# A change to a kernel

A Trainium2 kernel in raw Bass. Each change is traced through the code before it is run; then its result is given, and at the end why.

## The inputs

From the reference program:

~~~python
D_MODEL = 2048
BATCH = 1
SEQ = 256
DEPTH = 2
MIX_WIDTH = D_MODEL
MLSTM_WIDTH = MIX_WIDTH // 2
MLSTM_HEADS = 4
MLSTM_DV = MLSTM_WIDTH // MLSTM_HEADS
MLSTM_DK = MLSTM_DV // 2
MLSTM_CHUNK = 64
POOL_WIDTH = MIX_WIDTH - MLSTM_WIDTH
POOL_WINDOWS = (2, 4, 8, 16)
POOL_GROUP = POOL_WIDTH // len(POOL_WINDOWS)
EVEN_SIZES = (MLSTM_HEADS * MLSTM_DK, MLSTM_HEADS * MLSTM_DK, MLSTM_WIDTH, MLSTM_WIDTH, MLSTM_HEADS, MLSTM_HEADS, POOL_WIDTH)
EVEN_IN = sum(EVEN_SIZES)
GLA_HEADS = 4
GLA_DK_TOTAL = D_MODEL // 2
GLA_DV_TOTAL = D_MODEL
GLA_DK = GLA_DK_TOTAL // GLA_HEADS
GLA_DV = GLA_DV_TOTAL // GLA_HEADS
GLA_GATE_RANK = 16
GLA_TAU = 16.0
GLA_CHUNK = 32
ODD_SIZES = (GLA_DK_TOTAL, GLA_DK_TOTAL, GLA_DV_TOTAL, GLA_DV_TOTAL, GLA_GATE_RANK)
ODD_IN = sum(ODD_SIZES)
PEER_KEYS = 128
PEER_EXPERTS = PEER_KEYS * PEER_KEYS
PEER_HEADS = 8
PEER_QDIM = 256
PEER_HALF = PEER_QDIM // 2
PEER_TOPK = 16
PEER_BLOCK = 128
N_EVEN = (DEPTH + 1) // 2
N_ODD = DEPTH // 2
def setup_inputs(seed: int = 0) -> dict:
    key = jax.random.key(seed)
    ks = jax.random.split(key, 21)
    f32 = jnp.float32
    def nrm(k, shape, std):
        return jax.random.normal(k, shape, f32) * std
    def gain(k, shape):
        return 1.0 + 0.02 * jax.random.normal(k, shape, f32)
    return {
        'x': jax.random.normal(ks[0], (BATCH, SEQ, D_MODEL), f32),
        'e_norm': gain(ks[1], (N_EVEN, D_MODEL)),
        'e_w_in': nrm(ks[2], (N_EVEN, D_MODEL, EVEN_IN), D_MODEL ** -0.5),
        'e_b_igate': nrm(ks[3], (N_EVEN, MLSTM_HEADS), 0.1),
        'e_b_fgate': 3.0 + nrm(ks[4], (N_EVEN, MLSTM_HEADS), 0.5),
        'e_head_gain': gain(ks[5], (N_EVEN, MLSTM_WIDTH)),
        'e_w_pool': nrm(ks[6], (N_EVEN, len(POOL_WINDOWS), POOL_GROUP, POOL_GROUP), POOL_GROUP ** -0.5),
        'e_pool_scale': gain(ks[7], (N_EVEN, POOL_WIDTH)),
        'e_w_out': nrm(ks[8], (N_EVEN, MIX_WIDTH, D_MODEL), MIX_WIDTH ** -0.5),
        'o_norm': gain(ks[9], (N_ODD, D_MODEL)),
        'o_w_in': nrm(ks[10], (N_ODD, D_MODEL, ODD_IN), D_MODEL ** -0.5),
        'o_w_gate': nrm(ks[11], (N_ODD, GLA_GATE_RANK, GLA_DK_TOTAL), GLA_GATE_RANK ** -0.5),
        'o_b_gate': nrm(ks[12], (N_ODD, GLA_DK_TOTAL), 0.1),
        'o_head_gain': gain(ks[13], (N_ODD, GLA_DV_TOTAL)),
        'o_w_out': nrm(ks[14], (N_ODD, GLA_DV_TOTAL, D_MODEL), GLA_DV_TOTAL ** -0.5),
        'f_norm': gain(ks[15], (DEPTH, D_MODEL)),
        'f_w_q': nrm(ks[16], (DEPTH, D_MODEL, PEER_HEADS * PEER_QDIM), D_MODEL ** -0.5),
        'f_sub_keys': nrm(ks[17], (DEPTH, PEER_HEADS, 2, PEER_KEYS, PEER_HALF), PEER_HALF ** -0.5),
        'f_u': nrm(ks[18], (DEPTH, PEER_EXPERTS, D_MODEL), D_MODEL ** -0.5),
        'f_v': nrm(ks[19], (DEPTH, PEER_EXPERTS, D_MODEL), PEER_HEADS ** -0.5),
        'final_norm': gain(ks[20], (D_MODEL,)),
    }
def setup_inputs(seed=0):
    import zlib
    import numpy as np
    out = dict(_drawn_inputs(seed))
    spreads = {}
    factors = {'e_b_igate': 200.0, 'o_head_gain': 28.488, 'final_norm': 23.652}
    for name, (base, spread) in spreads.items():
        noise = np.random.default_rng([zlib.crc32(name.encode()), seed]).standard_normal(out[name].shape)
        drawn = base * np.exp(spread * noise) if base else spread * noise
        out[name] = jnp.asarray(drawn.astype(out[name].dtype))
    for name, factor in factors.items():
        out[name] = (out[name] * factor).astype(out[name].dtype)
    return out
~~~

## The kernel

This version passes the check below. Parts that the changes do not touch are left out, as marked.

~~~python
from contextlib import ExitStack
import concourse.bass as bass
import numpy as np
from concourse import mybir
F32 = mybir.dt.float32
F32R = mybir.dt.float32r
BF16 = mybir.dt.bfloat16
U32 = mybir.dt.uint32
ALU = mybir.AluOpType
ACT = mybir.ActivationFunctionType
AX = mybir.AxisListType
P = 128
D = 2048
T = 256
TB = T // P
KB = D // P
# ... lines 17 to 25 left out
N_KEYS = 128
HEADS = 8
TOPK = 16
ITEMS = TB * HEADS
DIRECT = N_KEYS // 2
SC_TOKENS = 16
SC_TURNS = T // SC_TOKENS
# ... lines 33 to 38 stand in the diff
RING = 4
HELD = 3
NEG = -1e30
PHASES = [("qk", 0, 16), ("v", 0, 16), ("p", 0, 16), ("o", 0, 16), ("out", 0, 32), ("wq", 0, 32),
          ("u", 0, 256), ("vt", 0, 256),
          ("qk", 1, 32), ("r", 1, 32), ("v", 1, 32), ("out", 1, 32), ("wq", 1, 32),
          ("u", 1, 256), ("vt", 1, 256)]
SLAB0, _n = {}, 0
for _name, _layer, _k in PHASES:
    SLAB0[_name, _layer] = _n
# ... lines 49 to 57 left out
XT, HT = 0, 4096
# ... lines 59 to 66 left out
F_GAIN, F_SCALED, F_OUT = 8192, 10240, 12288
K_QS, K_TK, K_SC, K_KEYS = 20480, 20992, 24576, 30720
def decoder_kernel(nc, x_in, dense0, dense1, u0, u1, v_tab, keys, gains, last_gain, gates_in, w_pool, inv_count,
                   w_glow, w_gate, out):
    ctx = ExitStack()
    with ctx:
        def sb(name, shape, dt=F32):
            return ctx.enter_context(nc.sbuf_tensor(name, shape, dt))
        def S(name):
            return ctx.enter_context(nc.semaphore(name))
        spill = nc.dram_tensor("x_spill", (P, TB * D), F32).ap()
        big = sb("big", [P, 32768])
        act_hi_t = sb("act_hi_t", [P, KB, T], F32R)
        act_lo_t = sb("act_lo_t", [P, KB, T], F32R)
# ... lines 81 to 91 left out
        epst = sb("epst", [P, 1])
# ... lines 93 to 107 left out
        small = sb("small", [P, 16])
# ... lines 109 to 111 left out
        ps = ctx.enter_context(nc.psum_tensor("ps", [P, 8, 512], F32))
        s_x = [S(f"s_x{c}") for c in range(4)]
        s_landed = [S(f"s_landed{s}") for s in range(RING)]
        s_gain = S("s_gain")
        s_consts = S("s_consts")
        s_spill = S("s_spill")
        s_reload = S("s_reload")
# ... lines 119 to 121 left out
        s_lo = S("s_lo")
        s_used = S("s_used")
# ... lines 124 to 126 left out
        s_xadd = S("s_xadd")
# ... lines 128 to 135 left out
        s_scaled = S("s_scaled")
        s_last_gain = S("s_last_gain")
# ... lines 138 to 179 left out
        s_sc = S("s_sc")
# ... lines 181 to 187 left out
        s_hot2 = S("s_hot2")
        s_hot_free = S("s_hot_free")
        s_ones = S("s_ones")
        s_gelu = S("s_gelu")
        s_mix = S("s_mix")
# ... lines 193 to 198 stand in the diff
            a = big[:, o:o + n]
            return a if k is None else a.rearrange("p (k t) -> p k t", k=k)
        def pool_bank(j):
            return ps[:, (5, 6, 7, 2)[j // 2], T * (j % 2):T * (j % 2) + T]
        SCORES_AT, OUTPUTS_AT = (0, 1, 3, 5), (2, 4, 6, 7)
# ... lines 204 to 207 left out
        GLA_AT = 1
# ... lines 209 to 236 left out
        def xs(tb, c):
            return at(XT + D * tb + 512 * c, 512)
        def rows_added(k, n):
            return 8 * (k - 1) + n
        CHUNKS = KB // 2
        FILL = {("h", 0): 0, ("y", 0): 1, ("k", 0): 2, ("h", 1): 3, ("y", 1): 4, ("k", 1): 5}
        block = ctx.enter_context(nc.Block())
        @block.sync
        def _(sp):
            for c in range(4):
                sp.dma_start(at(XT + 1024 * c, 1024), x_in[:, c // 2, 1024 * (c % 2):1024 * (c % 2 + 1)]).then_inc(s_x[c], 16)
            sp.dma_start(gain[:, :], gains).then_inc(s_gain, 16)
            def load(slot, n, src, wait=True):
                if wait:
                    sp.wait_ge(s_used, n - (RING - 1))
# ... lines 252 to 282 left out
        def _(pool):
# ... lines 284 to 324 left out
            pool.memset(credit[:, :], 0.0).then_inc(s_g, 4)
            pool.wait_ge(s_g, 4)
            pool.memset(credit[:, :], 0.0).then_inc(s_sc, 1)
            pool.wait_ge(s_sc, 1)
            pool.memset(credit[:, :], 0.0).then_inc(s_sc_ps, 1)
            def whole(fill):
                for c in range(CHUNKS):
                    pool.wait_ge(s_alo, KB * fill + 2 * c + 2)
                    pool.tensor_tensor(at(HT + 512 * c, 512, 2), act_hi_t[:, 2 * c:2 * c + 2, :].bitcast(F32),
                                       act_lo_t[:, 2 * c:2 * c + 2, :].bitcast(F32), ALU.add).then_inc(s_h, 1)
# ... lines 335 to 343 left out
            for g in range(4):
# ... lines 345 to 348 left out
                pool.tensor_tensor(pt, src, pt, ALU.subtract).then_inc(s_mixed, 1)
            def exponents():
# ... lines 351 to 354 left out
                pool.tensor_tensor(at(O_QE, 2048).rearrange("p (g t) -> p g t", t=G_SUB), b3,
                                   b3[:, :, mid:mid + 1].broadcast_to([P, 128, G_SUB]), ALU.subtract).then_inc(s_karg, 1)
                for g in range(T // G_SUB):
                    s0, n = g // G_PER * P, G_SUB * (g % G_PER + 1)
                    ref = G_SUB * g + mid
                    if g == 2:
                        for o, t in ((O_QX, P), (O_KX, 0)):
                            pool.tensor_tensor(at(o, 1024, 8), b8[:, :, t:t + P],
                                               b8[:, :, P - 1:P].broadcast_to([P, 8, P]), ALU.subtract).then_inc(s_karg, 1)
                    if g >= KE_BUFS:
                        pool.wait_ge(s_att_ps, att_count(g - KE_BUFS))
                    pool.tensor_tensor(ke_buf(g)[:, :, 0:n], b8[:, :, s0:s0 + n],
                                       b8[:, :, ref:ref + 1].broadcast_to([P, 8, n]), ALU.subtract).then_inc(s_karg, 1)
            for layer in range(2):
                if layer == 1:
                    whole(FILL["h", 1])
                    exponents()
                pool.wait_ge(s_xadd, rows_added(2 * layer + 1, 8))
                for c in range(PIECES):
                    pool.wait_ge(s_used, SLAB0["wq", layer] + 3 * c + 1)
                    pool.dma_start(spill[:, PIECE * c:PIECE * (c + 1)], at(XT + PIECE * c, PIECE)).then_inc(s_spill, 16)
# ... lines 376 to 387 stand in the diff
                    pool.dma_start(big[0:G_RANK, O_WGATE:O_WGATE + 1024], w_gate).then_inc(s_consts, 16)
                    pool.dma_start(at(K_KEYS, 2048), keys[1]).then_inc(s_keys, 16)
        @block.scalar
        def _(act):
            pending = [None]
# ... lines 393 to 397 left out
            def hi(slot, n):
                act.wait_ge(s_landed[slot], (n // RING + 1) * 16 if isinstance(n, int) else (n - slot) * 4 + 16)
                act.activation(w_hi[:, slot, :], w_raw[:, slot, :], ACT.Copy).then_inc(s_hi, 1)
# ... lines 401 to 410 left out
            def stream(name, layer, nblocks, evac, after=None):
# ... lines 412 to 428 left out
                def last():
# ... lines 430 to 434 left out
            def block_to(name, layer, o, func=ACT.Copy, width=T, skip=0, scale=1.0, hi_part=None):
                n0 = SLAB0[name, layer]
                turnwise = [0]
                def evac(b):
# ... lines 439 to 445 left out
                    act.wait_ge(s_used, b * 2 + (n0 + 2))
                    act.activation(dst, bank(par, T), func, scale=scale).then_inc(s_evac, 1)
                return evac
            def v_groups(layer, ngroups, o, row):
                n0 = SLAB0["v", layer]
                for g in range(ngroups):
# ... lines 452 to 459 left out
                    def evac(g=g):
                        act.wait_ge(s_used, n0 + 8 * g + 8)
                        for tb in range(TB):
                            act.activation(at(o + row * tb + 512 * g, 512), bank(3 + 2 * (g % 2) + tb),
                                           ACT.Copy).then_inc(s_vevac, 1)
                    pending[0] = evac
            def square(k, n):
                tb, c = ROWS[k][n]
                if k == 0:
                    act.wait_ge(s_x[2 * tb + c // 2], 16)
                else:
                    act.wait_ge(s_xadd, rows_added(k, n + 1))
                i = 4 * tb + c
                act.activation(at(HT + 512 * i, 512), xs(tb, c), ACT.Square,
                               accum_out=ssq[:, i:i + 1]).then_inc(s_square, 1)
            def deviation(k, tb):
                act.wait_ge(s_msum, TB * k + tb + 1)
                act.activation(root[:, tb:tb + 1], msum[:, tb:tb + 1], ACT.Sqrt, bias=epst[:, 0:1],
                               scale=1.0 / D).then_inc(s_root, 1)
            def deviations(k, n0=0):
                for n in range(n0, FIRST_DONE[k]):
                    square(k, n)
                deviation(k, 0)
# ... lines 483 to 490 stand in the diff
                                   scale=gain[:, G_NORM[k] + j:G_NORM[k] + j + 1]).then_inc(s_ahi, 1)
            def norm(k, n0):
                hi(0, n0)
                hi(1, n0 + 1)
                turned_hi(k)
                hi(2, n0 + 2)
                hi(3, n0 + 3)
            def out_squares(layer):
# ... lines 499 to 504 stand in the diff
                deviations(k, 6)
            def next_two(name, layer, b):
                n = SLAB0[name, layer] + 2 * b + 4
                hi(n % RING, n)
                hi((n + 1) % RING, n + 1)
            def chunk_hi(c):
# ... lines 511 to 519 stand in the diff
                act.wait_ge(s_grow, 1)
                chain(act.activation(rows(2), rows(1), ACT.Exp, scale=-1.0))
                act.activation(rows(2), rows(2), ACT.Ln, bias=1.0).then_inc(s_grow_act, 1)
                act.wait_ge(s_rows, 1)
                act.activation(rows(5), rows(1), ACT.Exp, scale=-1.0).then_inc(s_floor, 1)
# ... lines 525 to 545 left out
                beside = {b: (lambda h=h: exponentials(h)) for h, b in enumerate(SCORES_AT)}
# ... lines 547 to 552 left out
                beside = {0: squares, 1: roots, 4: lambda: pooled(range(4)), 5: lambda: pooled(range(4, 8))}
# ... lines 554 to 559 left out
                act.wait_ge(s_used, SLAB0["out", 0] - 1)
                for c in range(CHUNKS // 2):
                    chunk_hi(c)
                evac(7)
                for h in range(M_HEADS):
                    act.wait_ge(s_y, h + 1)
                    chunk_hi(CHUNKS // 2 + h)
# ... lines 567 to 573 stand in the diff
                    act.activation(big[0:G_RANK, O_GLT:O_GLT + T], ps[0:G_RANK, 7, 0:T], ACT.Copy).then_inc(s_gl, 1)
                def o_root(h):
                    act.wait_ge(s_ssq_ps, 2 + h + 1)
                    act.activation(at(O_B + T * h, T), o_sum(h), ACT.Sqrt, bias=epst[:, 0:1],
                                   scale=1.0 / G_DV).then_inc(s_hstd, 1)
# ... lines 579 to 596 left out
                beside = {1: gl_copy, 5: decay_exp, 6: decay_ln, 13: q_exp}
# ... lines 598 to 609 left out
                def v_evac(g):
                    act.wait_ge(s_used, SLAB0["v", 1] + 8 * g + 8)
                    for tb in range(TB):
                        act.activation(at(O_V + 2048 * tb + 512 * g, 512), bank(V_BANKS[g % 2][tb]),
                                       ACT.Copy).then_inc(s_vevac, 1)
                def o_evac(h):
                    act.wait_ge(s_o_ps, h + 1)
                    act.activation(at(O_KE + 1024 * h, 1024), banks(O_BANK, 2), ACT.Square).then_inc(s_osq, 1)
                    act.activation(at(HT + 1024 * h, 1024), banks(O_BANK, 2), ACT.Copy).then_inc(s_o, 1)
                act.wait_ge(s_evac, BLOCK0["out", 1])
                for g in range(G_HEADS):
                    for q in range(8):
                        if g and q == 0:
                            v_evac(g - 1)
                        if g == G_HEADS - 1 and q == 6:
                            act.wait_ge(s_used, SLAB0["out", 1] - 2)
# ... lines 626 to 644 left out
            def experts(layer):
                norm(2 * layer + 1, SLAB0["wq", layer])
                qbase = SLAB0["wq", layer]
# ... lines 648 to 676 left out
                ubase = SLAB0["u", layer]
                def ge(b, par, first=False):
                    act.wait_ge(s_used, b * 2 + (ubase + 2))
                    dst = at(b * T, T) if isinstance(b, int) else big[:, bass.ds(b * T, T)]
                    act.activation(dst, bank(par, T), ACT.Gelu).then_inc(s_evac, 1)
                act.wait_ge(s_spill, 16 * PIECES * (layer + 1))
# ... lines 683 to 697 left out
                def inside(b, par):
                    act.wait_ge(s_used, b * 2 + (ubase + 2))
                    act.activation(bank(par, T), bank(par, T), ACT.Gelu).then_inc(s_gelu, 1)
                def weighted(i, s):
                    act.wait_ge(s_key1, i * 8 + (8 * (SC_TURNS * layer - SC_FIRST) + s + 1))
# ... lines 703 to 708 left out
                def halves(n, k):
                    act.wait_ge(s_hot_free, n * 2 + (SC_TURNS * 8 * layer + 2))
                    act.wait_ge(s_g, n + (SC_TURNS * 4 * layer + 3))
                    low = ps[:, 4 + 2 * (k % 2):6 + 2 * (k % 2), :].rearrange("p b (x c e) -> p (b x) c e", x=2, c=WPARTS)
                    act.activation(whole_w[:, :, :], low[:, :, 1, :], ACT.Copy).then_inc(s_part, 1)
# ... lines 714 to 727 left out
                with act.Fori(SC_FIRST + 1, N_KEYS // 4) as i:
                    mix_turn(i)
                vbase = SLAB0["vt", layer]
                def c_hi(block_, buf):
                    src = at(block_ * T, T) if isinstance(block_, int) else big[:, bass.ds(block_ * T, T)]
                    act.activation(act_hi_t[:, buf, :], src, ACT.Copy).then_inc(s_chi, 1)
# ... lines 734 to 746 stand in the diff
                    for q in blocks:
                        hi(2 * q % 4, i * 2 * V_TURN + (vbase + 2 * q))
                        c_hi(i * V_TURN + q, q)
                        hi(2 * q % 4 + 1, i * 2 * V_TURN + (vbase + 2 * q + 1))
                v_blocks(0, range(2, V_TURN))
                act.wait_ge(s_mix, (N_KEYS - DIRECT) * (layer + 1))
                with act.Fori(1, N_KEYS // V_TURN - 1) as i:
                    v_blocks(i, range(V_TURN))
                i = N_KEYS // V_TURN - 1
                v_blocks(i, range(V_TURN - 4))
                for s in range(8):
# ... lines 758 to 768 stand in the diff
                act.activation(at(F_OUT + D + 512 * c, 512), at(F_SCALED + 512 * c, 512), ACT.Copy,
                               scale=rroot[:, 1:2]).then_inc(s_fin_act, 1)
        @block.vector
        def _(dve):
            count = [0]
# ... lines 774 to 777 left out
            def lo(slot, n):
                dve.wait_ge(s_hi, n + 1)
                dve.tensor_tensor(w_lo[:, slot, :], w_raw[:, slot, :], w_hi[:, slot, :].bitcast(F32),
                                  ALU.subtract).then_inc(s_lo, 1)
# ... lines 782 to 795 left out
            def residual(layer):
                n0 = SLAB0["out", layer]
                for s in range(RING, 32):
                    lo(s % RING, n0 + s)
                    if s % 8 == 3:
                        g = s // 8 - 1
                        dve.wait_ge(s_used, n0 + 8 * g + 8)
                        for tb in range(TB):
                            dve.tensor_tensor(xs(tb, g), xs(tb, g), bank(OUT_BANKS[layer][g % 2][tb]),
                                              ALU.add).then_inc(s_xadd, 1)
                k = 2 * layer + 1
                for tb in range(TB):
                    if tb == 0:
                        dve.wait_ge(s_ypart, 4 * layer + 1)
                    else:
                        dve.wait_ge(s_used, n0 + 32)
                    dve.tensor_tensor(xs(tb, 3), xs(tb, 3), bank(OUT_BANKS[layer][1][tb]), ALU.add).then_inc(s_xadd, 1)
                    deviation(k, tb)
            def deviation(k, tb):
                dve.wait_ge(s_square, 8 * k + (8 if tb else FIRST_DONE[k]))
                dve.tensor_reduce(msum[:, tb:tb + 1], ssq[:, 4 * tb:4 * tb + 4], AX.X, ALU.add).then_inc(s_msum, 1)
                dve.wait_ge(s_root, TB * k + tb + 1)
                ins = dve.reciprocal(rroot[:, tb:tb + 1], root[:, tb:tb + 1])
                if k == 4:
                    ins.then_inc(s_diag, 1)
# ... lines 821 to 828 stand in the diff
                                             scalar=gain[:, G_NORM[k] + j:G_NORM[k] + j + 1],
                                             in1=act_hi_t[:, j, :].bitcast(F32).rearrange("p (b t) -> p b t", b=TB),
                                             op0=ALU.mult, op1=ALU.subtract).then_inc(s_alo, 1)
            def next_two(name, layer, b):
                n = SLAB0[name, layer] + 2 * b + 4
                lo(n % RING, n)
                lo((n + 1) % RING, n + 1)
            def chunk_lo(fill, c):
                dve.wait_ge(s_ahi, KB * fill + 2 * c + 2)
                dve.tensor_tensor(act_lo_t[:, 2 * c:2 * c + 2, :], at(HT + 512 * c, 512, 2),
                                  act_hi_t[:, 2 * c:2 * c + 2, :].bitcast(F32), ALU.subtract).then_inc(s_alo, 2)
            def norm(k, fill, n0):
                lo(0, n0)
                lo(1, n0 + 1)
                turned_lo(k, fill)
# ... lines 844 to 854 stand in the diff
                dve.wait_ge(s_consts, 16 * N_CONSTS)
                dve.wait_ge(s_pool, POOL_CONSTS)
                dve.wait_ge(s_gates_ps, 1)
                chain(dve.tensor_scalar(rows(0), ps[0:4, 7, 0:T], gbias[0:4, 0:1], None, ALU.add))
                chain(dve.tensor_scalar(rows(3), ps[32:36, 7, 0:T], gbias[0:4, 1:2], None, ALU.add))
                dve.scalar_tensor_tensor(out=rows(1), in0=rows(3), scalar=-1.0, in1=rows(3), op0=ALU.mult,
# ... lines 861 to 869 left out
                dve.tensor_tensor(rows(1), rows(0), rows(3), ALU.add).then_inc(s_rows, 1)
                v_groups(0, 2)
                ahead(SLAB0["p", 0])
                def masked(h):
                    dve.wait_ge(s_d_ps, h + 1)
                    dve.tensor_tensor(at(E_PE + 384 * h, 384), bank(3 + h % 2, 384), at(E_MASK, 384),
                                      ALU.add).then_inc(s_dm, 1)
                def weights(h):
# ... lines 878 to 880 left out
                    dve.scalar_tensor_tensor(out=pe_h, in0=bank(5 + h % 2, 384), scalar=M_DK ** -0.5, in1=pe_h,
                                             op0=ALU.mult, op1=ALU.mult).then_inc(s_s, 1)
                def output(h):
# ... lines 884 to 889 left out
                    dve.tensor_tensor(at(HT + 2048 + 512 * h, 512, 2), bank(7, 512, 2),
                                      stdv[:, :].unsqueeze(1).broadcast_to([P, 2, T]), ALU.mult).then_inc(s_hn, 1)
# ... lines 892 to 894 left out
                def normalised(h):
# ... lines 896 to 898 left out
                    for j in (2 * h, 2 * h + 1):
                        tile = at(HT + 2048 + T * j, T)
                        ins = dve.scalar_tensor_tensor(out=tile, in0=tile, scalar=gain[:, G_EH + j:G_EH + j + 1],
                                                       in1=r, op0=ALU.mult, op1=ALU.mult)
                    chain(ins)
                def gated(h):
                    dve.wait_ge(s_evac, BLOCK0["o", 0] + 2 * h + 2)
                    y = at(HT + 2048 + 512 * h, 512)
                    dve.tensor_tensor(y, y, at(E_SO + 512 * h, 512), ALU.mult).then_inc(s_y, 1)
# ... lines 908 to 922 stand in the diff
                for c in range(CHUNKS // 2, CHUNKS):
                    chunk_lo(FILL["y", 0], c)
                next_two("o", 0, 7)
                residual(0)
            def odd():
# ... lines 928 to 935 left out
                def magnitude():
                    biased(1)
                    dve.wait_ge(s_bias, 2)
                    dve.scalar_tensor_tensor(out=at(O_KE + 2048, 2048), in0=at(O_KE, 2048), scalar=-1.0,
                                             in1=at(O_KE, 2048), op0=ALU.mult, op1=ALU.max).then_inc(s_la, 1)
# ... lines 941 to 950 left out
                def q_mul():
                    dve.wait_ge(s_evac, BLOCK0["qk", 1] + 8)
                    dve.wait_ge(s_kexp, 1)
                    dve.scalar_tensor_tensor(out=at(O_QE, 2048), in0=at(O_QE, 2048), scalar=G_DK ** -0.5,
                                             in1=at(O_Q, 2048), op0=ALU.mult, op1=ALU.mult).then_inc(s_ke, 1)
                def k_mul(g):
                    if g == 2:
                        dve.wait_ge(s_kexp, 4)
                        dve.scalar_tensor_tensor(out=at(O_QX, 1024, 8), in0=at(O_QX, 1024, 8), scalar=G_DK ** -0.5,
                                                 in1=at(O_Q, 2048, 8)[:, :, P:T], op0=ALU.mult,
                                                 op1=ALU.mult).then_inc(s_ke, 1)
                        dve.wait_ge(s_kexp, 5)
                        dve.tensor_tensor(at(O_KX, 1024, 8), at(O_KX, 1024, 8), at(O_K, 2048, 8)[:, :, 0:P],
                                          ALU.mult).then_inc(s_ke, 1)
# ... lines 965 to 968 left out
                    dve.tensor_tensor(ke, ke, at(O_K, 2048, 8)[:, :, s0:s0 + n], ALU.mult).then_inc(s_ke, 1)
                def causal():
                    dve.wait_ge(s_att_ps, T // G_SUB + 1)
                    for hp in range(2):
                        dve.tensor_tensor(at(O_ATT + 512 * hp, 512, 2), bank(3 + hp, 512, 2),
                                          tri01[:, :].unsqueeze(1).broadcast_to([P, 2, T]), ALU.mult).then_inc(s_att, 1)
                        dve.tensor_tensor(at(O_ATT + 1024 + 512 * hp, 512, 2)[:, :, P:T],
                                          bank(5 + hp, 512, 2)[:, :, P:T],
                                          tri01[:, 0:P].unsqueeze(1).broadcast_to([P, 2, P]), ALU.mult).then_inc(s_att, 1)
                beside = {2: [lambda: biased(0)], 3: [magnitude], 7: [decay, lambda: decay_sum(range(4))],
# ... lines 979 to 983 left out
                beside = {GLA_AT + i: [lambda i=i: k_mul(2 * i), lambda i=i: k_mul(2 * i + 1)] for i in range(8)}
# ... lines 985 to 1071 left out
            def experts(layer):
                norm(2 * layer + 1, FILL["k", layer], SLAB0["wq", layer])
                ubase = SLAB0["u", layer]
                def topk_turn(item, n0, slabs):
                    steps = list(topk_steps(item))
                    dve.sem_clear(s_tk)
                    tk_count[0] = 0
                    per = -(-len(steps) // len(slabs))
                    for s in slabs:
                        lo(s % 4, n0 + s)
                        for _ in range(per):
# ... lines 1083 to 1096 stand in the diff
                dve.tensor_tensor(cv[:, :, :], cv[:, :, :], csum[:, :].unsqueeze(2).broadcast_to([P, ITEMS, TOPK]),
                                  ALU.subtract).then_inc(s_cvs, 1)
                lo(0, ubase + 8 * (SC_FIRST - 1))
                lo(1, ubase + 8 * (SC_FIRST - 1) + 1)
                dve.wait_ge(s_cexp, layer + 1)
                chain(dve.tensor_reduce(csum[:, :], cv[:, :, :], AX.X, ALU.add))
                chain(dve.reciprocal(csum[:, :], csum[:, :]))
                dve.tensor_tensor(cv[:, :, :], cv[:, :, :], csum[:, :].unsqueeze(2).broadcast_to([P, ITEMS, TOPK]),
                                  ALU.mult).then_inc(s_slots, 1)
# ... lines 1106 to 1113 left out
                mixed0, spread0 = (N_KEYS - DIRECT) * layer, SC_TURNS * 4 * layer
                def gathered(n, k):
                    dve.wait_ge(s_part, n + spread0)
                    halves = ps[:, 4 + 2 * (k % 2):6 + 2 * (k % 2), :].rearrange("p b (x c e) -> p (b x) c e", x=2, c=WPARTS)
                    dve.tensor_tensor(whole_w[:, :, :], halves[:, :, 0, :], whole_w[:, :, :], ALU.add).then_inc(s_sum, 1)
                def spread(n, mixed):
                    if not (isinstance(mixed, int) and mixed == 0):
                        dve.wait_ge(s_mix, mixed + mixed0)
                    dve.wait_ge(s_sum, n + spread0)
# ... lines 1123 to 1125 left out
                    dve.tensor_tensor(dst, dst, whole_w[:, :, :].rearrange("p t e -> p e t"), ALU.mult).then_inc(s_g, 1)
# ... lines 1127 to 1134 left out
                def mix(n, par):
                    dve.wait_ge(s_g, n + (spread0 + 3))
                    dve.wait_ge(s_gelu, n + mixed0)
                    b = n + (DIRECT - 1)
                    dst = at(b * T, T) if isinstance(b, int) else big[:, bass.ds(b * T, T)]
                    dve.tensor_tensor(dst, dst, bank(par, T), ALU.mult).then_inc(s_mix, 1)
# ... lines 1141 to 1164 left out
                scatter_turn(SC_TURNS - 1)
                vbase = SLAB0["vt", layer]
                m0 = N_KEYS * layer
                def c_lo(block_, m, buf):
                    dve.wait_ge(s_chi, m + 1)
# ... lines 1170 to 1186 stand in the diff
                    for q in blocks:
                        lo(2 * q % 4, i * 2 * V_TURN + (vbase + 2 * q))
                        c_lo(i * V_TURN + q, i * V_TURN + (m0 + q), q)
                        lo(2 * q % 4 + 1, i * 2 * V_TURN + (vbase + 2 * q + 1))
                v_blocks(0, range(2, V_TURN))
# ... lines 1192 to 1202 stand in the diff
                    if c < 2:
                        dve.wait_ge(s_used, vbase + 2 * N_KEYS - RING)
                    elif n < 7:
                        dve.wait_ge(s_ypart, 4 * layer + 1 + (n - 4) + 1)
                    else:
# ... lines 1208 to 1223 stand in the diff
                                             scalar=rroot[:, tb:tb + 1], in1=at(F_GAIN + 512 * c, 512),
                                             op0=ALU.mult, op1=ALU.mult).then_inc(s_fin, 1)
                if layer == 1:
                    dve.wait_ge(s_diag, TB * k + 1)
                    finished(0, 0)
# ... lines 1229 to 1235 left out
                if layer == 1:
                    dve.wait_ge(s_diag, TB * k + 2)
# ... lines 1238 to 1244 left out
        def _(pe):
# ... lines 1246 to 1249 left out
            def half_block(slot, n, b, half, fill=None):
                pe.wait_ge(s_lo, n + 1)
                for k in range(8):
                    kb = 8 * half + k
                    if fill is not None:
                        pe.wait_ge(s_alo, KB * fill + max(kb, 3) + 1)
# ... lines 1256 to 1258 left out
                ins.then_inc(s_used, 1)
# ... lines 1260 to 1306 left out
            def out_gemm(layer, beside):
                n0 = SLAB0["out", layer]
                def piece(g, q, tb):
# ... lines 1310 to 1336 left out
            def even():
# ... lines 1338 to 1407 left out
                beside = {b: (lambda h=h: scores(h)) for h, b in enumerate(SCORES_AT)}
# ... lines 1409 to 1413 left out
            def odd():
# ... lines 1415 to 1453 left out
                beside = {1: low, 2: lambda: gate(0), 3: lambda: gate(1), 5: cleared}
# ... lines 1455 to 1490 left out
                v0 = SLAB0["v", 1]
# ... lines 1492 to 1512 left out
            def experts(layer):
# ... lines 1514 to 1534 left out
                def scatter_turn(i):
                    for b in range(4):
                        if isinstance(i, int) and b < 2:
                            pe.wait_ge(s_evac, ub + DIRECT + b - 1)
                        else:
                            pe.wait_ge(s_mix, i * 4 + ((N_KEYS - DIRECT) * layer + b - 1))
# ... lines 1541 to 1574 left out
                v0, m0 = SLAB0["vt", layer], N_KEYS * layer
                def v_piece(s, half, buf, tb, n, first=False):
                    t, c = slice(P * tb, P * (tb + 1)), slice(512 * n, 512 * (n + 1))
                    o = bank(4 * half + 2 * n + tb)
                    pe.matmul(o, act_lo_t[:, buf, t], w_hi[:, s % 4, c], start=first, stop=False, skip_group_check=True)
                    pe.matmul(o, act_hi_t[:, buf, t], w_lo[:, s % 4, c], start=False, stop=False, skip_group_check=True)
                    return pe.matmul(o, act_hi_t[:, buf, t], w_hi[:, s % 4, c], start=False, stop=False,
# ... lines 1582 to 1596 stand in the diff
                            ins.then_inc(s_used, 1)
                v_blocks(0, range(V_TURN))
                with pe.Fori(1, N_KEYS // V_TURN - 1) as i:
                    v_blocks(i, range(V_TURN))
                v_blocks(N_KEYS // V_TURN - 1, range(V_TURN - 4))
                for s in range(8 - HELD):
                    if s < 4:
                        pe.wait_ge(s_clo, m0 + N_KEYS - 4 + s + 1)
                    pe.wait_ge(s_lo, v0 + 2 * N_KEYS - 8 + s + 1)
                    for tb in range(TB):
# ... lines 1607 to 1622 stand in the diff
            experts(0)
            odd()
            experts(1)
INPUTS = ["x_in", "dense0", "dense1", "u0", "u1", "v_tab", "keys", "gains", "last_gain", "gates_in", "w_pool", "inv_count",
          "w_glow", "w_gate"]
# ... lines 1628 to 1676 left out
~~~

## The check

Each version is built for the chip and then run in the instruction-level simulator with its race detector on. The run must end, and the outputs must be finite and agree with the reference within bounds. A version can fail by a data race, a semaphore race, a deadlock, NaN or inf, wrong values, a read of memory that it has not written, or a refusal by the build. The simulator fills memory that was never written with NaN and refuses most reads of bytes that still belong to an earlier tile. The race detector takes semaphore waits and drains, with what follows from them, as order. Queue order serves between TensorE's matmuls and transposes, except in the row-tile case below; on another engine it does not order a compute instruction's write after an earlier compute instruction's read, whatever the distance. It also counts as data races, when nothing orders them, two engines on one PSUM bank and 32-partition quadrant, reads included; two matmuls from different row tiles of one tiling mode into one bank and quadrant; and two Pool instructions in which different Q7 cores both read or both write the same 16 partitions, the cores being counted from each operand's start partition. A wait on an engine's compute instruction covers its earlier compute instructions. Most reads of SBUF or PSUM bytes last written under another tensor's name are refused, padding included.

## Change 1, to the kernel above

~~~diff
--- before.py
+++ after.py
@@ -33,6 +33,10 @@
 WPARTS = 2
 PIECES = 8
 PIECE = KB * T // PIECES
+BACK = 16
+BACK_PIECE = KB * T // BACK
+GAIN_PIECES = 8
+GAIN_FROM = 5
 SC_FIRST = DIRECT // 4
 V_TURN = 8
 SLAB = 1024
@@ -193,6 +197,8 @@
         s_part = S("s_part")
         s_sum = S("s_sum")
         s_g = S("s_g")
+        s_chi_first = S("s_chi_first")
+        s_clo_first = S("s_clo_first")
         s_chi = S("s_chi")
         s_clo = S("s_clo")
         def at(o, n, k=None):
@@ -376,12 +382,16 @@
                 pool.wait_ge(s_spill, 16 * PIECES * (layer + 1))
                 pool.wait_ge(s_slots, layer + 1)
                 pool.memset(at(DIRECT * T, (N_KEYS - DIRECT) * T), 1.0).then_inc(s_ones, 1)
-                for c in range(PIECES):
-                    pool.wait_ge(s_used, SLAB0["vt", layer] + 2 * KB + RING + 4 * c)
-                    pool.dma_start(at(XT + PIECE * c, PIECE), spill[:, PIECE * c:PIECE * (c + 1)]).then_inc(s_reload, 16)
-                if layer == 1:
-                    pool.wait_ge(s_used, SLAB0["vt", 1] + N_KEYS + RING)
-                    pool.dma_start(at(F_GAIN, D), last_gain).then_inc(s_last_gain, 16)
+                for c in range(BACK):
+                    n = SLAB0["vt", layer] + 2 * KB + RING + 12 * c
+                    piece = slice(BACK_PIECE * c, BACK_PIECE * (c + 1))
+                    pool.wait_ge(s_used, n)
+                    pool.dma_start(at(XT + BACK_PIECE * c, BACK_PIECE), spill[:, piece]).then_inc(s_reload, 16)
+                    g = c - GAIN_FROM
+                    if layer == 1 and 0 <= g < GAIN_PIECES:
+                        w = D // GAIN_PIECES
+                        pool.wait_ge(s_used, n + 6)
+                        pool.dma_start(at(F_GAIN + w * g, w), last_gain[:, w * g:w * (g + 1)]).then_inc(s_last_gain, 16)
                 if layer == 0:
                     pool.wait_ge(s_used, SLAB0["qk", 1])
                     pool.dma_start(at(O_WGL, 256), w_glow).then_inc(s_consts, 16)
@@ -483,8 +493,10 @@
                 for n in range(FIRST_DONE[k], 8):
                     square(k, n)
                 deviation(k, 1)
-            def turned_hi(k):
-                for j in range(KB):
+            def root_table():
+                act.activation(small[:, 14:15], epst[:, 0:1], ACT.Sqrt)
+            def turned_hi(k, js=range(KB)):
+                for j in js:
                     if j % 4 == 0:
                         act.wait_ge(s_turned, TB * KB * k + KB + j + 4)
                     act.activation(act_hi_t[:, j, :].rearrange("p (b t) -> p b t", b=TB), turned(j), ACT.Copy,
@@ -499,6 +511,8 @@
                 n0, k = SLAB0["out", layer], 2 * layer + 1
                 for s in range(RING, 32):
                     hi(s % RING, n0 + s)
+                    if s == 8 and layer == 0:
+                        root_table()
                     if s % 8 == 3:
                         square(k, s // 8 * 2 - 2)
                         square(k, s // 8 * 2 - 1)
@@ -511,9 +525,15 @@
                 act.activation(act_hi_t[:, 2 * c:2 * c + 2, :], at(HT + 512 * c, 512, 2), ACT.Copy).then_inc(s_ahi, 2)
             def even():
                 act.wait_ge(s_pool, IDENT_CONSTS)
+                root_table()
                 deviations(0)
                 act.wait_ge(s_gain, 16)
-                norm(0, 0)
+                hi(0, 0)
+                turned_hi(0, range(8))
+                hi(1, 1)
+                turned_hi(0, range(8, KB))
+                hi(2, 2)
+                hi(3, 3)
                 stream("qk", 0, 8, block_to("qk", 0, E_Q))
                 ahead(SLAB0["v", 0])
                 rows = lambda r: big[0:4, E_ROWS + T * r:E_ROWS + T * (r + 1)]
@@ -567,7 +587,7 @@
                 next_two("o", 0, 7)
                 out_squares(0)
             def odd():
-                deviations(2)
+                deviations(2, 4)
                 norm(2, SLAB0["qk", 1])
                 def gl_copy():
                     act.wait_ge(s_gl_ps, 1)
@@ -734,13 +754,16 @@
                 last = SC_TURNS * 4
                 hi(0, vbase)
                 halves(last - 1, 2)
+                act.wait_ge(s_g, SC_TURNS * 2 * (2 * layer + 1) + 4)
+                act.wait_ge(s_used, vbase - 1)
+                act.activation(act_hi_t[:, 0, 0:P], at(0, P), ACT.Copy).then_inc(s_chi_first, 1)
+                halves(last, 3)
                 hi(1, vbase + 1)
-                halves(last, 3)
+                inside(N_KEYS - 1, 1)
                 act.wait_ge(s_g, SC_TURNS * 4 * (layer + 1) + 4)
-                act.wait_ge(s_used, vbase - 1)
-                c_hi(0, 0)
+                act.activation(act_hi_t[:, 0, P:T], at(P, P), ACT.Copy).then_inc(s_chi, 1)
                 c_hi(1, 1)
-                inside(N_KEYS - 1, 1)
+                root_table()
                 hi(2, vbase + 2)
                 hi(3, vbase + 3)
                 def v_blocks(i, blocks):
@@ -758,11 +781,14 @@
                     hi(s % 4, vbase + 2 * N_KEYS - 8 + s)
                     if s < 4:
                         c_hi(N_KEYS - 4 + s, V_TURN - 4 + s)
+                    if s >= 6:
+                        square(2 * layer + 2, 2 * s - 12)
+                        square(2 * layer + 2, 2 * s - 11)
             even()
             experts(0)
             odd()
             experts(1)
-            deviations(4)
+            deviations(4, 4)
             act.wait_ge(s_diag, TB * 4 + 2)
             act.wait_ge(s_scaled, 2)
             for c in range(2):
@@ -821,8 +847,8 @@
                 else:
                     chain(ins)
                     dve.tensor_scalar(diag[:, tb, :], ident[:, :], rroot[:, tb:tb + 1], None, ALU.mult).then_inc(s_diag, 1)
-            def turned_lo(k, fill):
-                for j in range(KB):
+            def turned_lo(k, fill, js=range(KB)):
+                for j in js:
                     if j % 4 == 0:
                         dve.wait_ge(s_ahi, KB * fill + j + 4)
                     dve.scalar_tensor_tensor(out=act_lo_t[:, j, :].rearrange("p (b t) -> p b t", b=TB), in0=turned(j),
@@ -844,11 +870,16 @@
                 lo(2, n0 + 2)
                 lo(3, n0 + 3)
             def even():
-                dve.wait_ge(s_gain, 16)
                 dve.wait_ge(s_pool, IDENT_CONSTS)
                 for tb in range(TB):
                     deviation(0, tb)
-                norm(0, FILL["h", 0], 0)
+                dve.wait_ge(s_gain, 16)
+                lo(0, 0)
+                turned_lo(0, FILL["h", 0], range(8))
+                lo(1, 1)
+                turned_lo(0, FILL["h", 0], range(8, KB))
+                lo(2, 2)
+                lo(3, 3)
                 stream("qk", 0, 16)
                 ahead(SLAB0["v", 0])
                 rows = lambda r: big[0:4, E_ROWS + T * r:E_ROWS + T * (r + 1)]
@@ -908,15 +939,21 @@
                 beside = {b: (lambda h=h: head_scores(h)) for h, b in enumerate(SCORES_AT)}
                 beside.update({b: (lambda h=h: output(h)) for h, b in enumerate(OUTPUTS_AT)})
                 for b in range(8):
-                    next_two("p", 0, b)
-                    beside[b]()
+                    if b == 6:
+                        n = SLAB0["p", 0] + 2 * b + 4
+                        lo(n % RING, n)
+                        beside[b]()
+                        lo((n + 1) % RING, n + 1)
+                    else:
+                        next_two("p", 0, b)
+                        beside[b]()
                 beside = {b: (lambda h=b - 2: normalised(h)) for b in range(2, 6)}
                 for b in range(7):
                     next_two("o", 0, b)
                     if b in beside:
                         beside[b]()
-                for h in range(3):
-                    gated(h)
+                    if b >= 4:
+                        gated(b - 4)
                 for c in range(CHUNKS // 2):
                     chunk_lo(FILL["y", 0], c)
                 gated(3)
@@ -1083,14 +1120,16 @@
                             if steps:
                                 steps.pop(0)()
                 qbase = SLAB0["wq", layer]
-                with dve.Fori(1, 6) as i:
+                with dve.Fori(1, 4) as i:
                     for s in range(RING):
                         lo(s, i * RING + (qbase + s))
-                dve.wait_ge(s_sc, 16 * layer + 3)
-                topk_turn(0, qbase + 24, range(8))
+                for item in range(2):
+                    dve.wait_ge(s_sc, 16 * layer + 2 * item + 3)
+                    topk_turn(item, qbase + 16 + 8 * item, range(8))
                 ahead(ubase)
                 dve.wait_ge(s_sc, 16 * (layer + 1) + 1)
-                topk_turn(1, ubase, range(4, 8))
+                for s in range(RING):
+                    lo(s, ubase + RING + s)
                 with dve.Fori(1, ITEMS - 1) as i:
                     topk_turn(i + 1, i * 8 + ubase, range(8))
                 chain(dve.tensor_copy(csum[:, :], cv[:, :, 0:1].rearrange("p i k -> p (i k)")))
@@ -1170,17 +1209,23 @@
                     src = at(block_ * T, T) if isinstance(block_, int) else big[:, bass.ds(block_ * T, T)]
                     dve.tensor_tensor(act_lo_t[:, buf, :], src, act_hi_t[:, buf, :].bitcast(F32),
                                       ALU.subtract).then_inc(s_clo, 1)
+                def first_lo(t):
+                    return dve.tensor_tensor(act_lo_t[:, 0, t], big[:, t], act_hi_t[:, 0, t].bitcast(F32), ALU.subtract)
                 last = SC_TURNS * 4
                 mix(last - 1, 0)
                 lo(0, vbase)
                 gathered(last - 1, 2)
                 spread(last - 1, last - 1)
-                lo(1, vbase + 1)
+                dve.wait_ge(s_chi_first, layer + 1)
+                first_lo(slice(0, P)).then_inc(s_clo_first, 1)
                 gathered(last, 3)
                 spread(last, last - 1)
-                c_lo(0, m0, 0)
+                lo(1, vbase + 1)
+                dve.wait_ge(s_g, last + (spread0 + 4))
+                mix(last, 1)
+                dve.wait_ge(s_chi, m0 + 1)
+                first_lo(slice(P, T)).then_inc(s_clo, 1)
                 c_lo(1, m0 + 1, 1)
-                mix(last, 1)
                 lo(2, vbase + 2)
                 lo(3, vbase + 3)
                 def v_blocks(i, blocks):
@@ -1192,11 +1237,6 @@
                 with dve.Fori(1, N_KEYS // V_TURN - 1) as i:
                     v_blocks(i, range(V_TURN))
                 v_blocks(N_KEYS // V_TURN - 1, range(V_TURN - 4))
-                for s in range(8):
-                    lo(s % 4, vbase + 2 * N_KEYS - 8 + s)
-                    if s < 4:
-                        c_lo(N_KEYS - 4 + s, m0 + N_KEYS - 4 + s, V_TURN - 4 + s)
-                dve.wait_ge(s_reload, 16 * PIECES * (layer + 1))
                 k = 2 * layer + 2
                 def add(n):
                     tb, c = BY_BANK[n]
@@ -1208,16 +1248,26 @@
                         dve.wait_ge(s_used, vbase + 2 * N_KEYS)
                     dve.tensor_tensor(xs(tb, c), xs(tb, c), bank(2 * c + tb),
                                       ALU.add).then_inc(s_xadd, 1)
-                for n in range(4):
+                def scaled(c):
+                    dve.tensor_tensor(at(F_SCALED + 512 * c, 512), xs(1, c), at(F_GAIN + 512 * c, 512),
+                                      ALU.mult).then_inc(s_scaled, 1)
+                for s in range(8):
+                    lo(s % 4, vbase + 2 * N_KEYS - 8 + s)
+                    if s < 4:
+                        c_lo(N_KEYS - 4 + s, m0 + N_KEYS - 4 + s, V_TURN - 4 + s)
+                    if s == 5:
+                        dve.wait_ge(s_reload, 16 * BACK * (layer + 1))
+                    if s in (5, 6):
+                        add(2 * s - 10)
+                        add(2 * s - 9)
+                if layer == 1:
+                    dve.wait_ge(s_last_gain, 16 * GAIN_PIECES)
+                    dve.wait_ge(s_xadd, rows_added(k, 4))
+                    scaled(0)
+                for n in range(4, 6):
                     add(n)
                 if layer == 1:
-                    dve.wait_ge(s_last_gain, 16)
-                    dve.wait_ge(s_xadd, rows_added(k, 4))
-                    for c in range(2):
-                        dve.tensor_tensor(at(F_SCALED + 512 * c, 512), xs(1, c), at(F_GAIN + 512 * c, 512),
-                                          ALU.mult).then_inc(s_scaled, 1)
-                for n in range(4, 6):
-                    add(n)
+                    scaled(1)
                 deviation(k, 0)
                 def finished(tb, c):
                     dve.scalar_tensor_tensor(out=at(F_OUT + D * tb + 512 * c, 512), in0=xs(tb, c),
@@ -1582,15 +1632,21 @@
                                      skip_group_check=True)
                 def v_blocks(i, blocks):
                     for q in blocks:
-                        pe.wait_ge(s_clo, i * V_TURN + (m0 + q + 1))
                         first = isinstance(i, int) and i == 0 and q == 0
+                        if not first:
+                            pe.wait_ge(s_clo, i * V_TURN + (m0 + q + 1))
                         for half in range(2):
                             s = 2 * q + half
                             pe.wait_ge(s_lo, i * 2 * V_TURN + (v0 + s + 1))
                             if first and half:
                                 pe.wait_ge(s_g, SC_TURNS * 4 * (layer + 1) + 4)
-                            for n in (1, 0):
-                                for tb in range(TB):
+                            for tb in range(TB):
+                                if first and not half:
+                                    if tb == 0:
+                                        pe.wait_ge(s_clo_first, layer + 1)
+                                    else:
+                                        pe.wait_ge(s_clo, m0 + 1)
+                                for n in (1, 0):
                                     if first and not half and n == 0:
                                         pe.wait_ge(s_mix, (N_KEYS - DIRECT) * (layer + 1) - 1 + tb)
                                     ins = v_piece(s, half, q, tb, n, first)
@@ -1607,16 +1663,14 @@
                         for n in range(2):
                             ins = v_piece(s, s // 4, V_TURN - 4 + s % 4, tb, n)
                     ins.then_inc(s_used, 1)
-                for tb in range(TB):
-                    for n in range(2):
-                        for s in range(8 - HELD, 8):
-                            if tb == 0 and n == 0:
-                                pe.wait_ge(s_lo, v0 + 2 * N_KEYS - 8 + s + 1)
-                            ins = v_piece(s, 1, V_TURN - 4 + s % 4, tb, n)
-                            if tb == 1 and n == 1:
-                                ins.then_inc(s_used, 1)
-                        if tb == 0 or n == 0:
+                for s in range(8 - HELD, 8):
+                    pe.wait_ge(s_lo, v0 + 2 * N_KEYS - 8 + s + 1)
+                    for tb, n in ((0, 0), (0, 1), (1, 0)):
+                        ins = v_piece(s, 1, V_TURN - 4 + s % 4, tb, n)
+                        if s == 7:
                             ins.then_inc(s_ypart, 1)
+                for s in range(8 - HELD, 8):
+                    v_piece(s, 1, V_TURN - 4 + s % 4, 1, 1).then_inc(s_used, 1)
                 if layer == 0:
                     turn(2)
             even()
~~~

### Trace

1. The hunks, in order.
 - Constants: `BACK = 16`, `BACK_PIECE = 256`, `GAIN_PIECES = 8`, `GAIN_FROM = 5`. New semaphores `s_chi_first` and `s_clo_first`.
 - Pool: the spill reload becomes 16 DMAs, the `last_gain` load 8 (`s_reload`, `s_last_gain`, `XT`, `F_GAIN`).
 - ACT: `root_table` writes `small[:, 14:15]`; `turned_hi` takes `js`; `even()` puts `hi(1, 1)` between halves of the turn; `deviations(2, 4)` and `deviations(4, 4)`; V start split over token halves of `act_hi_t[:, 0]`; four squares in the V tail.
 - DVE: `s_gain` wait moved; `turned_lo` split; one `lo` after `output`; `gated` interleaved; top-k item 1 moved into `wq`; V start split; adds and `scaled` moved earlier.
 - PE: first V block is tb-outer, on `s_clo_first`; the held tail is reordered (banks 4 to 7, `s_ypart`, `s_used`).

2. Reload. Piece c is `at(256*c, 256)`, exactly expert block c. It waits `s_used >= vbase + 36 + 12*c`. c=0: 36 slabs, blocks 0..17 consumed. c=7: 120, blocks 0..59. c=15: 216 of 256. A consumed block has been read by ACT (`s_chi`), then DVE (`s_clo`), then PE, so the DMA write follows both readers. The reader waits `16 * BACK * (layer + 1)`, 256 then 512, the whole sum of increments issued; sharing a semaphore is safe at a full total. Layer 1's spill writes follow `s_xadd`, which follows layer 0's reload wait. Closed.

3. Gain. Piece g goes to columns 8192+256g, block 32+g, when c=5+g, at `n + 6`: g=0 at 102 slabs (blocks 0..50), g=7 at 186 (blocks 0..92). Block 39 is long consumed. Thresholds 96, 102, 108 rise. `dve.wait_ge(s_last_gain, 16 * GAIN_PIECES)` is 128 = 8*16. Closed.

4. `root_table`. Input `epst` is read after `act.wait_ge(s_pool, IDENT_CONSTS)`; `deviation` rests on that same Pool point through DVE, so `epst` is written. Does column 14 of `small` belong to something? Its views are in left-out lines; the statistics printed (`ssq` 8, `msum` 2, `root` 2, `rroot` 2 columns) would fill 14 even if all lay there. Nothing printed reads column 14. Repeated writes are separated by ACT waits on `s_msum`, which DVE reaches only after later ACT squares. Sqrt with a one-column SBUF operand is legal.

5. `even()` start. ACT: `hi(0)`, turns 0..7, `hi(1)`, turns 8..15. DVE: `lo(0)`, turns 0..7 on `s_ahi` 4 and 8, `lo(1)` on `s_hi` 2, turns 8..15. Can DVE stall ACT? ACT's turns wait only `s_turned` from PE's transposes, and `hi(1)` only a landed slab. PE slab 0 waits `s_lo` 1 and `s_alo >= max(kb,3)+1`, as it did. Gain is first read after the new `s_gain` wait on DVE; ACT waits before its turn. No cycle.

6. `p` stream, b=6: n = p+16. `output(2)` precedes `lo(p+17)`. PE's block 6 uses slabs p+12 and p+13, whose lo came at b=4; p+15 came at b=5. Nothing before the o phase needs p+17, and `s_lo` still rises in slab order. Closed.
 `gated(0..2)` now run at b=4,5,6. `normalised(0..2)` ran at b=2..4 and end with `chain`. `gated(2)` needs the evacuation of o block 5, slabs 10 and 11, whose lo came at b=3. No later DVE work is needed. Closed.

7. Top-k. `Fori(1, 4)` covers wq slabs 4..15; item 0 covers 16..23, item 1 covers 24..31. Then `ahead(ubase)`, then u slabs 4..7, and the loop begins at `8 + ubase`. Every slab has one `lo`, in order. Item 0 waits `s_sc >= 3` with slabs 0..15 available, enough for eight query blocks; two scored blocks are needed. Item 1 waits 5, four scored blocks, with twelve available. `K_QS` spans 512 columns, two blocks, so the score lag should be small. Is item 1's data covered by 5? One Pool increment plus four scored blocks covers heads 0 and 1 if blocks are head halves; the store is left out. The final full wait of `16*(layer+1)+1` still precedes items 2 onward. `sem_clear(s_tk)` follows a whole turn, as it does between loop trips where nothing else separates them.

8. V start, semaphore cycle. last=64. ACT: `hi(0)`, `halves(63)` (`s_g` 66), then `s_g` 36 (layer 1: 100) and `s_used >= vbase - 1`, write `act_hi_t[:, 0, 0:P]`, `halves(64)` on `s_g` 67, `hi(1)`, `inside(127)` on `s_used = vbase`, `s_g` 68. DVE: mix(63), `lo(0)`, gathered(63), spread(63) giving 67, wait `s_chi_first`, first lo half, gathered(64), spread(64) giving 68, `lo(1)`, mix(64), then `s_chi`. Does the `s_used` wait hang because `halves(64)` is later? PE's block 127 needs slabs already lo'd in the last scatter turn and bank 1, freed by mix(62); the last gather pair 6,7 was freed by gathered(62). The last scatter turn of PE is partly left out, but no printed line makes block 127 wait on part 64. `hi(1)` and `lo(1)` come in matching order, and `inside` precedes mix(64). No cycle is seen.

9. V start, data. Sixteen tokens a turn and four spreads a turn: tokens 0..127 finish with spread 32, `s_g` 36; that is what the early read waits. Spread 63 or 64 touches tokens 240..255, so `at(0, P)` is disjoint from them. The second half is read after 68. `s_used >= vbase - 1` means the last half 0, which reads kb 0..7, is done; buffers 0 and 1 are free and half 1 reads kb 8..15. DVE's overwrite of `act_lo_t[:, 0]` follows through `s_chi_first`. The new DVE wait `last + (spread0 + 4)` orders mix(64)'s block after spread(64), replacing the order the moved `c_lo` gave. `s_chi` and `s_clo` still gain one per block.

10. PE first block. tb=0 waits `s_clo_first`: bank 2, then bank 0 after `s_mix` 63 (layer 0), when mix(63) has left bank 0. tb=1 waits `s_clo` m0+1: bank 3, then bank 1 after mix(64). Half 1 waits `s_g` 68 before banks 4..7. Could bank 2 still have a reader, since `s_clo_first` is earlier than the old wait? Its earlier use is in left-out lines. Each bank starts once.

11. Tail. DVE at s=5 does lo(5), then adds 0,1 on `s_used = vbase+252`, met by slabs s=0..3; PE needs only lo 0..3 for that. Banks 0..3 take half 0, s<4, so PE is then on banks 4..7. ACT does `hi(6)` before squares 0,1, so DVE's lo(6) is not blocked; `hi(7)` precedes squares 2,3. Squares write `HT` columns of blocks 16..31, consumed long before, after a DVE add. `deviations(k, 4)` takes up at n=4, so `s_square` totals hold.

12. Held pieces. At s=7, `(0,0),(0,1),(1,0)` raise `s_ypart` for banks 4, 6, 5, the order adds 4..6 consume. `(1,1)` then gives the three `s_used`, reaching vbase+256 for add 7; each slot is released only after its last use. `scaled(0)` waits adds and gain; `scaled(1)` follows, and ACT still waits 2. `F_SCALED` blocks 40..43 are consumed.

13. Weighing. No fault was met. The riskiest new access is ACT's early read of `at(0, P)` with its overwrite of `act_hi_t[:, 0, 0:P]`, closed by the `s_g` 36/100 and `s_used, vbase - 1` waits. What is left is in unprinted lines: bank 2's last reader, the score layout and the columns of `small`. The forecast is a pass.

Verdict before the run: it passes the check (chance of passing: 83 in 100).

### Result

The version passed the check. It also gave the right result on a Trainium2 chip.

## Why change 1 passed

A near version failed with a data race:

~~~text
RaceCondition: Single-core race (core 0)
READ(big) without proper synchronization with prior op WRITE(big) which is DVE instruction #1356, but this READ is only synchronized with DVE instructions through #1355.
Prior Instruction I-4541 : DVE TensorTensor wait:S[s_sum]>=64 out=[dt.float32@big_set+252:[[32768, 128], [256, 128], [1, 4]]] in=[dt.float32@big_set+252:[[32768, 128], [256, 128], [1, 4]], dt.float32@whole_w_53_set:[[512, 128], [1, 128], [128, 4]]] op=AluOpType.mult  update:S[s_g]++1
[cut]
~~~

From that version to this one:

~~~diff
--- before.py
+++ after.py
@@ -1222,4 +1222,5 @@
                 spread(last, last - 1)
                 lo(1, vbase + 1)
+                dve.wait_ge(s_g, last + (spread0 + 4))
                 mix(last, 1)
                 dve.wait_ge(s_chi, m0 + 1)
~~~

The easiest break is the moved `mix(last, 1)`. With `last` = 64 it multiplies block 64 + 63 = 127 in place. `spread(last, last - 1)` has just multiplied four tokens of all 128 blocks, so it too writes block 127.

The wait inside `mix` is `s_g` >= n + 3 = 67 in layer 0. Pool supplies 4 and spread 63 brings 67, so that wait does not cover spread 64, which brings 68. The added `dve.wait_ge(s_g, last + (spread0 + 4))` asks for 68.

The near version lacks only that line. Its message names as prior write a DVE multiply on `big` at offset 252, 128 steps of 256, 4 columns, under `S[s_sum]>=64`: spread 64 of layer 0. The reader is cut; likely it is `mix(last, 1)`, ordered only through the instruction before that write.

The rule comes from the check and the message: DVE queue order does not order this read after write. The Vector page agrees in requiring a semaphore, but it measured that one intervening DVE op removed staleness, and `lo(1, vbase + 1)` intervenes. The near version on a chip is not run.

In the earlier kernel `c_lo(0, m0, 0)` stood before `mix(last, 1)`. It waits on `s_chi`, which ACT raises only after `s_g` reaches 68.

The trace in hindsight. Step 9 decided it: it says the new wait "orders mix(64)'s block after spread(64), replacing the order the moved `c_lo` gave". The near run confirms this.

Step 9 is loose in one number: "Spread 63 or 64 touches tokens 240..255". The message shows spread 64 at tokens 252..255, and at four a spread 63 takes 248..251; the disjointness from `at(0, P)` holds.

Step 13 ranked ACT's early read as riskiest; the near run shows the `mix` order as the point that broke.

Steps 4, 7, 8 and 10 rested in part on left-out lines: the columns of `small`, the score layout, the last scatter turn and bank 2's last reader. The pass settles those doubts for the check, and the chip run gave the right result.

To carry over. When an in-place DVE operation is moved ahead of an operation whose semaphore wait indirectly ordered it after a same-engine write, check that its own wait counts that last write, not the one before it.
